# A change to a kernel

A Trainium2 kernel in Tile for eight cores. Each change is traced through the code before it is run; then its result is given, and at the end why.

## The inputs

From the reference program:

~~~python
D_MODEL = 1024
BATCH = 1
SEQ = 2048
DEPTH = 1
N_BRANCH = 4
BRANCH_W = D_MODEL // 2
DN_HEADS = 4
DN_DK = BRANCH_W // DN_HEADS
DN_DV = BRANCH_W // DN_HEADS
DN_CHUNK = 64
CONV_W = 4
GM_GROUPS = 4
GM_CH = BRANCH_W // GM_GROUPS
GM_CHUNK = 128
SW_HEADS = 8
SW_KV_HEADS = 2
SW_HD = BRANCH_W // SW_HEADS
SW_WINDOW = 128
SW_BLOCK = 128
MEM_LEN = 256
XM_HEADS = 4
XM_HD = BRANCH_W // XM_HEADS
EPS = 1e-6
NEG_INF = -1e30
IN_SPLITS = [
    3 * BRANCH_W,
    BRANCH_W,
    DN_HEADS,
    DN_HEADS,
    2 * BRANCH_W,
    BRANCH_W,
    SW_HEADS * SW_HD,
    SW_KV_HEADS * SW_HD,
    SW_KV_HEADS * SW_HD,
    BRANCH_W,
    XM_HEADS * XM_HD,
    BRANCH_W,
    N_BRANCH * D_MODEL,
]
D_IN = sum(IN_SPLITS)
kernel_name = "hybrid_parallel_gated_deltanet_gmlp_swa_memory"
_drawn_inputs = setup_float32
def setup_float32(seed: int = 0) -> dict:
    key = jax.random.key(0)
    ks = jax.random.split(key, 20)
    f32 = jnp.float32
    nrm = lambda k, shape, scale: jax.random.normal(k, shape, f32) * scale
    dt = jnp.exp(jax.random.uniform(ks[8], (DEPTH, DN_HEADS), f32,
                                    math.log(1e-3), math.log(1e-1)))
    return {
        "x": nrm(ks[0], (BATCH, SEQ, D_MODEL), 1.0),
        "mem": nrm(ks[1], (BATCH, MEM_LEN, D_MODEL), 1.0),
        "norm_pre": 1.0 + nrm(ks[2], (DEPTH, D_MODEL), 0.1),
        "norm_post": 1.0 + nrm(ks[3], (DEPTH, D_MODEL), 0.1),
        "norm_mem": 1.0 + nrm(ks[4], (DEPTH, D_MODEL), 0.1),
        "w_in": nrm(ks[5], (DEPTH, D_MODEL, D_IN), D_MODEL ** -0.5),
        "conv_w": nrm(ks[6], (DEPTH, CONV_W, 3 * BRANCH_W), CONV_W ** -0.5),
        "a_log": jnp.log(jax.random.uniform(ks[7], (DEPTH, DN_HEADS), f32, 1.0, 16.0)),
        "dt_bias": dt + jnp.log(-jnp.expm1(-dt)),
        "dn_norm": 1.0 + nrm(ks[9], (DEPTH, DN_DV), 0.1),
        "gm_norm": 1.0 + nrm(ks[10], (DEPTH, BRANCH_W), 0.1),
        "spatial_w": nrm(ks[11], (DEPTH, GM_GROUPS, GM_CHUNK, GM_CHUNK), GM_CHUNK ** -0.5),
        "spatial_b": 1.0 + nrm(ks[12], (DEPTH, GM_GROUPS, GM_CHUNK), 0.1),
        "sinks": nrm(ks[13], (DEPTH, SW_HEADS), 1.0),
        "w_mem_kv": nrm(ks[14], (DEPTH, D_MODEL, 2 * BRANCH_W), D_MODEL ** -0.5),
        "w_up": nrm(ks[15], (DEPTH, N_BRANCH, BRANCH_W, D_MODEL), BRANCH_W ** -0.5),
        "w_out": nrm(ks[16], (DEPTH, D_MODEL, D_MODEL), D_MODEL ** -0.5),
    }
def setup_float32(seed=0):
    import zlib
    import numpy as np
    out = dict(_drawn_inputs(seed))
    spreads = {}
    factors = {'norm_mem': 6.586, 'sinks': 64.0, 'dn_norm': 3.648, 'gm_norm': 8.0, 'spatial_b': 6.146}
    for name, (base, spread) in spreads.items():
        noise = np.random.default_rng([zlib.crc32(name.encode()), seed]).standard_normal(out[name].shape)
        drawn = base * np.exp(spread * noise) if base else spread * noise
        out[name] = __import__('jax').numpy.asarray(drawn.astype(out[name].dtype))
    for name, factor in factors.items():
        out[name] = (out[name] * factor).astype(out[name].dtype)
    return out
def setup_inputs():
    return {k: jnp.asarray(v).astype(jnp.bfloat16) for k, v in setup_float32(0).items()}
~~~

## The kernel

This version passes the check below. Parts that the changes do not touch are left out, as marked.

~~~python
from contextlib import ExitStack
import ml_dtypes
import numpy as np
import concourse.bass as bass
from concourse import mybir
from concourse.kernels.custom_comms.operand import get_peer_info
from concourse.libnrt import PhysicalAddress, logical_to_physical_core_id
F32 = mybir.dt.float32
BF = mybir.dt.bfloat16
U8 = mybir.dt.uint8
ALU = mybir.AluOpType
ACT = mybir.ActivationFunctionType
AX = mybir.AxisListType
EPS = 1e-6
NEG = -1e30
RG = [list(range(8))]
G0 = 5896
def input_shard_spec():
    return {"w_mem_kv": (None, None, ("core_a", "core_b", "hbm"))}
def _constants():
    p = np.arange(128)
    bf = ml_dtypes.bfloat16
# ... lines 23 to 45 left out
def kernel(tc, ins, outs):
    nc = tc.nc
    out = outs[0]
    V, S, G, T, SY = nc.vector, nc.scalar, nc.gpsimd, nc.tensor, nc.sync
# ... lines 50 to 58 left out
    PS = bass.MemoryType.PSUM
    es = ExitStack()
    with es:
        es.enter_context(tc.manual_schedule())
        cst = es.enter_context(tc.tile_pool(name="cst", bufs=1))
        wp = es.enter_context(tc.tile_pool(name="wp", bufs=5))
        act = es.enter_context(tc.tile_pool(name="act", bufs=1))
        tmp = es.enter_context(tc.tile_pool(name="tmp", bufs=2))
        pp = es.enter_context(tc.tile_pool(name="pp", bufs=1, space=PS))
        def mmb(name, shape=(128, 512), dt=F32):
            return pp.tile(list(shape), dt, name=name, tag="mm", bufs=3)
        def dnb(name, shape=(128, 512), dt=F32):
            return pp.tile(list(shape), dt, name=name, tag="dn", bufs=3)
        def axb(name, shape=(128, 512), dt=F32):
            return pp.tile(list(shape), dt, name=name, tag="ax", bufs=2)
        def t2k(name, shape, dt=BF):
            return tmp.tile(list(shape), dt, name=name, tag="t2k", bufs=4)
        warm = cst.tile([128, 512], BF, name="warm")
        V.memset(warm[:], 0.0)
        cb = cst.tile([128, 640], BF, name="cb")
        S.dma_start(out=cb[:], in_=cb_d[:, :])
        rows = cst.tile([65, 128], BF, name="rows")
        S.dma_start(out=rows[48:56, :], in_=ins["norm_pre"][0].rearrange("(k p) -> k p", p=128))
        S.preload_act_table_set("natural_log_exp_and_others")
        S.dma_start(out=rows[0:48, :], in_=ins["conv_w"][0].rearrange("j (t p) -> (j t) p", p=128))
        S.dma_start(out=rows[56:64, :], in_=ins["norm_mem"][0].rearrange("(k p) -> k p", p=128))
        S.dma_start(out=rows[64:65, :], in_=ins["dn_norm"][0:1, :])
# ... lines 86 to 88 left out
        att = es.enter_context(tc.tile_pool(name="att", bufs=1))
        early = ers.enter_context(tc.tile_pool(name="early", bufs=1))
        xt = early.tile([128, 3, 1024], BF, name="xt")
        def slab(c0, n=512):
            w = wp.tile([128, 8, n], BF, name="wslab", tag="w")
            SY.dma_start(out=w[:], in_=w_in[:, :, c0:c0 + n])
            return w
# ... lines 96 to 99 left out
        flag = cst.tile([128, 1], F32, name="flag")
        SY.dma_start(out=flag[:], in_=flag_d[bass.ds(pid * 128, 128), :])
        dtb = cst.tile([128, 4], BF, name="dtb")
        G.dma_start(out=dtb[:], in_=ins["dt_bias"][0:1, :].to_broadcast([128, 4]))
        alog = cst.tile([128, 4], BF, name="alog")
        G.dma_start(out=alog[:], in_=ins["a_log"][0:1, :].to_broadcast([128, 4]))
        e0 = cst.tile([128, 128], BF, name="e0")
        G.memset(e0[:], 0.0)
        G.memset(e0[0:1, :], 1.0)
        onesb = cst.tile([128, 128], BF, name="onesb")
        G.memset(onesb[:], 1.0 / 128.0)
        one1 = cst.tile([128, 1], BF, name="one1")
        G.memset(one1[:], 1.0)
        bsr = cst.tile([128, 512], BF, name="bsr")
        G.memset(bsr[:], 0.0)
        kz = att.tile([128, 2, 2, 384], BF, name="kz")
        G.memset(kz[:], 0.0)
        pidv = V.partition_id()
        second, third, done = [], [], set()
        pend, late = [], []
        def flush(everything=False):
            work = late[:] + pend[:]
            late.clear()
            pend.clear()
            for f in work:
                f()
            if everything and (late or pend):
                flush(True)
        cnt = {'b': 0, 's': 0, 'r': 0}
        def bulk():
            cnt['b'] += 1
            flush()
            return next(fill, None) is not None
        def step():
            cnt['s'] += 1 if second or third else 0
            if second and next(second[0], None) is None:
                second.clear()
            elif not second and third and next(third[0], None) is None:
                third.clear()
        def run(chain, odd=1):
            for r, n in enumerate(chain):
                step()
                for _ in range((odd if r % 2 else 1) if n is None else n):
                    bulk()
        wps = dnb("wps")
        for _ in range(11):
            T.matmul(wps[:], lhsT=warm[:, 0:128], rhs=warm[:], start=True, stop=True)
        ss = act.tile([128, 3], F32, name="ss")
        rr = act.tile([128, 3], F32, name="rr")
        hT = act.tile([128, 8, 384], BF, name="hT")
        pv = cst.tile([128, 65], F32, name="pv")
        convf = pv[:, 0:48].rearrange("p (j t) -> p j t", j=4)
        gpf, gmf, dnn = pv[:, 48:56], pv[:, 56:64], pv[:, 64:65]
        def xsum(t, dve=False):
            junk = t2k("junk", (128, 1024))
            if dve:
                V.scalar_tensor_tensor(out=junk[:], in0=xt[:, t, :], scalar=1.0, in1=xt[:, t, :], op0=ALU.mult, op1=ALU.mult, accum_out=ss[:, t:t + 1])
            else:
                S.activation(out=junk[:], in_=xt[:, t, :], func=ACT.Square, accum_out=ss[:, t:t + 1])
        def xrms(t):
            S.activation(out=rr[:, t:t + 1], in_=ss[:, t:t + 1], func=ACT.Ln, scale=1.0 / 1024, bias=EPS)
            S.activation(out=rr[:, t:t + 1], in_=rr[:, t:t + 1], func=ACT.Exp, scale=-0.5)
            if t == 0:
                V.tensor_mul(rr[:, 0:1], rr[:, 0:1], flag[:])
        def dummy(n):
            for _ in range(n):
                T.matmul(wps[:], lhsT=warm[:, 0:128], rhs=warm[:], start=True, stop=True)
        def xscale(t):
            V.tensor_scalar_mul(xt[:, t, :], xt[:, t, :], rr[:, t:t + 1])
# ... lines 169 to 198 left out
        def small(name, shape=(128, 2, 4)):
            return act.tile(list(shape), F32, name=name)
# ... lines 201 to 207 left out
        S.activation(out=nea[:], in_=alog[:], func=ACT.Exp)
        V.tensor_scalar_max(beta[:], bap[:, :, 0:4], -80.0)
        S.activation(out=beta[:], in_=beta[:], func=ACT.Exp, scale=-1.0)
        V.tensor_tensor(yv[:], bap[:, :, 4:8], dtb[:].unsqueeze(1).to_broadcast([128, 2, 4]), ALU.add)
        V.scalar_tensor_tensor(out=ay[:], in0=yv[:], scalar=-1.0, in1=yv[:], op0=ALU.mult, op1=ALU.max)
        S.activation(out=ay[:], in_=ay[:], func=ACT.Exp, scale=-1.0)
        S.activation(out=ay[:], in_=ay[:], func=ACT.Ln, bias=1.0)
        V.tensor_scalar_add(beta[:], beta[:], 1.0)
        V.reciprocal(beta[:], beta[:])
        V.scalar_tensor_tensor(out=sp[:], in0=yv[:], scalar=0.0, in1=ay[:], op0=ALU.max, op1=ALU.add)
        V.scalar_tensor_tensor(out=gg[:], in0=sp[:], scalar=-1.0, in1=nea[:].unsqueeze(1).to_broadcast([128, 2, 4]), op0=ALU.mult, op1=ALU.mult)
        xrms(0)
        S.preload_act_table_set("gelu_apprx_tanh_and_others")
        zs = {}
        def proj(w, i, evac, box, off=0):
            j = i % 2
            if j == 0:
                box[0] = mmb("psz", (128, 2, 256))
            ps = box[0]
            for k in range(8):
                T.matmul(ps[:, j, :], lhsT=w[:, k, off + i * 128:off + (i + 1) * 128], rhs=hT[:, k, 128:384], start=(k == 0), stop=(k == 7))
            if j == 1:
                pend.append(lambda: evac(i - 1, ps))
        def proj4(c0, evac, w=None, off=0):
            box = [None]
            if w is None:
                w = slab(c0)
            for i in range(4):
                proj(w, i, evac, box, off)
                yield 1
        def gmuv():
            yield from proj4(2056, lambda i, ps: S.activation(out=gu[:, i:i + 2, :], in_=ps[:], func=ACT.Gelu_apprx_tanh), wgu, 8)
            w = slab(2056 + 512)
            for t in range(2):
                ps = mmb("psgv")
                def evac(t=t, ps=ps):
                    S.activation(out=vn[:, t, :], in_=ps[:], func=ACT.Gelu_apprx_tanh)
                    junk = t2k("junk", (128, 512))
                    V.scalar_tensor_tensor(out=junk[:], in0=vn[:, t, :], scalar=1.0, in1=vn[:, t, :], op0=ALU.mult, op1=ALU.mult, accum_out=vs[:, t:t + 1])
# ... lines 247 to 252 left out
        vn = att.tile([128, 2, 512], BF, name="vn")
        gu = att.tile([128, 4, 256], BF, name="gu")
        vs = act.tile([128, 2], F32, name="vs")
# ... lines 256 to 264 left out
        dn = dns.enter_context(tc.tile_pool(name="dn", bufs=1))
        ghi = act.tile([128, 8], BF, name="ghi")
        glo = act.tile([128, 8], BF, name="glo")
# ... lines 268 to 270 left out
        gbc = dn.tile([128, 2, 8, 128], BF, name="gbc")
        for i, gx in enumerate((ghi, glo)):
            G.tensor_copy(gbc[:, i], gx[:].unsqueeze(2).to_broadcast([128, 8, 128]))
        Tm = dn.tile([128, 2, 4, 128], BF, name="Tm")
        TT = dn.tile([128, 2, 4, 128], BF, name="TT")
        for m in (Tm, TT):
            G.tensor_copy(m[:].rearrange("p t h c -> p (t h) c"), ident.unsqueeze(1).to_broadcast([128, 8, 128]))
        def zproj2(nm, c0):
            z = act.tile([128, 4, 256], BF, name="z" + nm)
            zs[nm] = z
            def evac(i, ps):
                th = t2k("th", (128, 2, 256))
                S.activation(out=th[:], in_=ps[:], func=ACT.Tanh, scale=0.5)
                late.append(lambda: V.scalar_tensor_tensor(out=z[:, i:i + 2, :], in0=th[:], scalar=1.0, in1=ps[:], op0=ALU.add, op1=ALU.mult))
            yield from proj4(c0, evac)
        mall = act.tile([128, 8, 256], BF, name="mall")
        qkv = dn.tile([128, 12, 256], BF, name="qkv")
        def taps(cacc, ps, ti):
            V.tensor_scalar_mul(cacc, ps[:, 0:256], convf[:, 0, ti:ti + 1])
            for j in range(1, 4):
                V.scalar_tensor_tensor(out=cacc, in0=ps[:, j:j + 256], scalar=convf[:, j, ti:ti + 1], in1=cacc, op0=ALU.mult, op1=ALU.add)
        def convmm(w, i, ps):
            for k in range(8):
                T.matmul(ps[:], lhsT=w[:, k, i * 128:(i + 1) * 128], rhs=hT[:, k, 125:384], start=(k == 0), stop=(k == 7))
        def conv(base):
            w = slab(base * 128)
            for i in range(4):
                ti = base + i
                ps = mmb("cps", (128, 259))
                convmm(w, i, ps)
                def evac(ps=ps, ti=ti):
                    cacc = t2k("cacc", (128, 256), F32)
                    taps(cacc[:], ps, ti)
                    th = t2k("th", (128, 256))
                    S.activation(out=th[:], in_=cacc[:], func=ACT.Tanh)
                    late.append(lambda: V.scalar_tensor_tensor(out=qkv[:, ti, :], in0=th[:], scalar=1.0, in1=cacc[:], op0=ALU.add, op1=ALU.mult))
                pend.append(evac)
                yield 1
        kacc = dn.tile([128, 4, 256], F32, name="kacc")
        kth = att.tile([128, 4, 256], BF, name="kth", tag="Pm", bufs=2)
        memt = att.tile([128, 2, 1024], BF, name="memt", tag="lg")
        wk = slab(512)
        for i in range(4):
            ps = dnb("kps", (128, 259))
            convmm(wk, i, ps)
            taps(kacc[:, i, :], ps, 4 + i)
            if i % 2:
                S.activation(out=kth[:, i - 1:i + 1, :], in_=kacc[:, i - 1:i + 1, :], func=ACT.Tanh)
            bulk()
            if i % 2:
                V.scalar_tensor_tensor(out=qkv[:, 3 + i:5 + i, :], in0=kth[:, i - 1:i + 1, :], scalar=1.0, in1=kacc[:, i - 1:i + 1, :], op0=ALU.add, op1=ALU.mult)
        flush(True)
        ksq = t2k("ksq", (128, 4, 256))
        V.tensor_mul(ksq[:], qkv[:, 4:8, :], qkv[:, 4:8, :])
        blk = cst.tile([128, 2, 7, 64], U8, name="blk")
        G.dma_start(out=blk[:].rearrange("p a b c -> p (a b c)"), in_=blk_d[:, :])
        G.dma_start(out=memt[:], in_=mem.rearrange("(t p) d -> p t d", p=128))
        qsw = att.tile([128, 4, 256], BF, name="qsw")
        qxm = att.tile([128, 4, 256], BF, name="qxm")
        vd = att.tile([128, 3, 2, 2, 64], BF, name="vd")
        ms2 = act.tile([128, 2], F32, name="ms2")
        gt = act.tile([128, 8, 4, 256], BF, name="gt")
        mT = act.tile([128, 8, 256], BF, name="mT")
        gmn = cst.tile([128, 512], BF, name="gmn")
        wsn = cst.tile([128, 4, 128], BF, name="wsn")
        sw0 = cst.tile([128, 256], BF, name="sw0")
        sinks = cst.tile([128, 8], BF, name="sinks")
        sinkf = act.tile([128, 8], F32, name="sinkf")
        gpost = cst.tile([128, 1024], BF, name="gpost")
        def memkv():
            memT = att.tile([128, 8, 256], BF, name="memT", tag="PTm")
            for t in range(2):
                junk = t2k("junk", (128, 1024))
                S.activation(out=junk[:], in_=memt[:, t, :], func=ACT.Square, accum_out=ms2[:, t:t + 1])
            S.activation(out=ms2[:], in_=ms2[:], func=ACT.Ln, scale=1.0 / 1024, bias=EPS)
            S.activation(out=ms2[:], in_=ms2[:], func=ACT.Exp, scale=-0.5)
            S.activation(out=vs[:], in_=vs[:], func=ACT.Ln, scale=1.0 / 512, bias=EPS)
            S.activation(out=vs[:], in_=vs[:], func=ACT.Exp, scale=-0.5)
            for t in range(2):
                V.tensor_scalar_mul(memt[:, t, :], memt[:, t, :], ms2[:, t:t + 1])
            yield 1
            yield 1
            wm = wp.tile([128, 8, 128], BF, name="wm", tag="w")
            SY.dma_start(out=wm[:], in_=ins["w_mem_kv"][0].rearrange("(k p) n -> p k n", p=128))
            yield 1
            yield 1
            for t in range(2):
                tp = axb("tpm", (128, 8, 128), BF)
                for k in range(8):
                    T.transpose(tp[:, k, :], memt[:, t, k * 128:(k + 1) * 128], ident)
                V.tensor_tensor(memT[:, :, t * 128:(t + 1) * 128], tp[:], gmf.unsqueeze(2).to_broadcast([128, 8, 128]), ALU.mult)
                yield 1
            yield 1
            mps = axb("mps", (128, 256))
            for k in range(8):
                T.matmul(mps[:], lhsT=wm[:, k, :], rhs=memT[:, k, :], start=(k == 0), stop=(k == 7))
            mkv = act.tile([128, 256], BF, name="mkv")
            S.copy(mkv[:], mps[:])
            with tc.collective(replica_groups=RG, shared_outs=[mall[:]], sems=1) as cc:
                (recv,) = cc.sems
                inc = cc.remote_dma_broadcast_einops(mall[:], mkv[:], remote_sem=recv, repeat="R p f -> S p R f")
                cc.wait_inc(recv, inc, acquire=[mall[:]])
            yield 1
        def swkv():
            w = slab(4104, 256)
            ps = mmb("psk", (128, 384))
            for k in range(8):
                T.matmul(ps[:], lhsT=w[:, k, 0:128], rhs=hT[:, k, :], start=(k == 0), stop=(k == 7))
            def ek():
                for kv in range(2):
                    for par in range(2):
                        S.copy(kz[par * 64:par * 64 + 64, kv, par, :], ps[kv * 64:kv * 64 + 64, :])
            pend.append(ek)
            yield 1
            ps2 = mmb("psv", (128, 3, 128))
            for t in range(3):
                for k in range(8):
                    T.matmul(ps2[:, t, :], lhsT=hT[:, k, t * 128:(t + 1) * 128], rhs=w[:, k, 128:256], start=(k == 0), stop=(k == 7))
            def ev():
                for r_ in range(2):
                    S.copy(vd[:, :, :, r_, :], ps2[:].rearrange("p t (v c) -> p t v c", v=2))
            pend.append(ev)
            yield 1
        def gmlp():
# ... lines 395 to 397 left out
            wsT = att.tile([128, 4, 128], BF, name="wsT")
# ... lines 399 to 413 left out
        def gate(n):
            for hf in range(2):
                yield from proj4(G0 + n * 1024 + hf * 512, lambda i, ps: S.activation(out=gt[:, hf * 4 + i:hf * 4 + i + 2, n, :], in_=ps[:], func=ACT.Tanh, scale=0.5))
        def swa():
            V.tensor_copy(sinkf[:], sinks[:])
            PTc = att.tile([128, 2, 2, 4, 2, 128], BF, name="PTc")
            for t in range(2):
                msk = sw0[:] if t == 0 else cb[:, 384:640]
                for i2 in range(2):
                    lg = att.tile([128, 4, 256], F32, name="lg", tag="lg")
                    mx = tmp.tile([128, 4], F32, name="mx")
                    sm_ = tmp.tile([128, 4], F32, name="sm_")
                    es_ = tmp.tile([128, 4], F32, name="es_")
                    sk = sinkf[:, i2 * 4:i2 * 4 + 4]
                    for i in range(2):
                        ps = axb("pss", (128, 2, 256))
                        for par in range(2):
                            T.matmul(ps[:, par, :], lhsT=qsw[:, i2 * 2 + i, t * 128:(t + 1) * 128], rhs=kz[:, i2, par, t * 128:t * 128 + 256], start=True, stop=True)
                        for par in range(2):
                            h = i * 2 + par
                            V.tensor_tensor_reduce(out=lg[:, h, :], in0=ps[:, par, :], in1=msk, scale=1.0, scalar=sk[:, h:h + 1], op0=ALU.add, op1=ALU.max, accum_out=mx[:, h:h + 1])
                        if i == 0:
                            yield 1
                    V.tensor_sub(es_[:], sk, mx[:])
                    V.tensor_scalar_mul(mx[:], mx[:], -1.0)
                    yield 1
                    Pm = att.tile([128, 4, 256], BF, name="Pm", tag="Pm", bufs=2)
                    for h in range(4):
                        S.activation(out=Pm[:, h, :], in_=lg[:, h, :], func=ACT.Exp, bias=mx[:, h:h + 1], accum_out=sm_[:, h:h + 1])
                    S.activation(out=es_[:], in_=es_[:], func=ACT.Exp)
                    yield 1
                    V.tensor_add(sm_[:], sm_[:], es_[:])
                    V.reciprocal(sm_[:], sm_[:])
                    for h in range(4):
                        V.tensor_scalar_mul(Pm[:, h, :], Pm[:, h, :], sm_[:, h:h + 1])
                    yield 1
                    tp = axb("tps", (128, 2, 2, 2, 128), BF)
                    for b in range(2):
                        for i in range(2):
                            for par in range(2):
                                T.transpose(tp[:, b, i, par, :], Pm[:, i * 2 + par, b * 128:(b + 1) * 128], ident)
                    S.copy(PTc[:, t, :, i2 * 2:i2 * 2 + 2, :, :].rearrange("p b i r q -> p b (i r q)"), tp[:].rearrange("p b i r q -> p b (i r q)"))
                    yield 1
            while "c" not in done:
                yield 1
            for i in range(4):
                ps = axb("pso", (128, 2, 2, 128))
                for t in range(2):
                    for b in range(2):
                        T.matmul(ps[:, t].rearrange("p r q -> p (r q)"), lhsT=vd[:, t + b, i // 2].rearrange("p r c -> p (r c)"), rhs=PTc[:, t, b, i].rearrange("p r q -> p (r q)"), start=(b == 0), stop=(b == 1))
                for par in range(2):
                    pr = slice(par * 64, par * 64 + 64)
                    z = zs["c"][pr, i, :].rearrange("p (t q) -> p t q", t=2)
                    V.scalar_tensor_tensor(out=z, in0=ps[pr, :, par, :], scalar=0.5, in1=z, op0=ALU.mult, op1=ALU.mult)
                yield 1
        def xm():
            mv = att.tile([128, 2, 512], BF, name="mv")
# ... lines 471 to 476 left out
            PTm = att.tile([128, 2, 4, 256], BF, name="PTm", tag="PTm")
            xsc = 128.0 ** -0.5
            for t in range(2):
                Pm = att.tile([128, 4, 256], BF, name="Pmm", tag="Pm", bufs=2)
                mx = tmp.tile([128, 4], F32, name="mxm")
                sm_ = tmp.tile([128, 4], F32, name="smm")
# ... lines 483 to 515 left out
        def load_up(n):
            wu = wp.tile([128, 4, 1024], BF, name="wup", tag="w")
            SY.dma_start(out=wu[:], in_=ins["w_up"][0, n].rearrange("(c p) d -> p c d", p=128))
            wup[n] = wu
        yb = {1: "b", 2: "c", 3: "m", 0: "a"}
        def up(n, t=None):
            if n not in wup:
                load_up(n)
            step_d, ts_ = (2, slice(0, 256)) if t is None else (4, slice(t * 128, (t + 1) * 128))
            for d in range(0, 8, step_d):
                ps = mmb("psu", (128, step_d, 512 // step_d))
                for j in range(step_d):
                    for c in range(4):
                        T.matmul(ps[:, j, :], lhsT=wup[n][:, c, (d + j) * 128:(d + j + 1) * 128], rhs=zs[yb[n]][:, c, ts_], start=(c == 0), stop=(c == 3))
                def evac(ps=ps, d=d):
                    m, g = mT[:, d:d + step_d, ts_], gt[:, d:d + step_d, n, ts_]
                    if n == 1:
                        V.scalar_tensor_tensor(out=m, in0=g, scalar=1.0, in1=ps[:], op0=ALU.add, op1=ALU.mult)
                    else:
                        pr = t2k("pr", (128, step_d, 512 // step_d))
                        V.scalar_tensor_tensor(out=pr[:], in0=g, scalar=1.0, in1=ps[:], op0=ALU.add, op1=ALU.mult)
                        V.tensor_add(m, m, pr[:])
                pend.append(evac)
                yield 1
        def both(a, b, na=1, nb=1):
            live = True
            while live:
                live = False
                for g, m in ((a, na), (b, nb)):
                    for _ in range(m):
                        v = next(g, None)
                        if v is not None:
                            live = True
                            yield v
        def bulk_stream():
            G.dma_start(out=gmn[:], in_=ins["gm_norm"][0:1, :].to_broadcast([128, 512]))
            G.dma_start(out=wsn[:], in_=ins["spatial_w"][0].rearrange("g p q -> p g q"))
            G.dma_start(out=bsr[0:1, :], in_=ins["spatial_b"][0:1].rearrange("o g p -> o (g p)"))
            SY.dma_start(out=sw0[:], in_=sw0_d[bass.ds(pid * 128, 128), :])
            G.dma_start(out=sinks[:], in_=ins["sinks"][0:1, :].to_broadcast([128, 8]))
            G.dma_start(out=gpost[:], in_=ins["norm_post"][0:1, :].to_broadcast([128, 1024]))
            yield from proj4(3592, lambda i, ps: S.mul(qsw[:, i:i + 2, :], ps[:], 0.125))
            yield from swkv()
            flush(True)
            second.append(memkv())
            yield from proj4(4872, lambda i, ps: S.copy(qxm[:, i:i + 2, :], ps[:]))
            flush(True)
            S.preload_act_table_set("exp_and_others")
            third.append(attn())
            yield from both(conv(8), gate(1), 1, 2)
            flush(True)
            done.add("v")
            yield from zproj2("b", 3080)
            flush(True)
            done.add("b")
            yield from both(conv(0), gate(2), 1, 2)
            flush(True)
            done.add("q")
            yield from zproj2("c", 4360)
            flush(True)
            done.add("c")
            yield from zproj2("m", 5384)
            flush(True)
            done.add("m")
            yield from gate(3)
            yield from zproj2("a", 1536)
            yield from gate(0)
            print('MS up2',cnt,bool(second),bool(third))
            while second or third:
                step()
            print('MS up2 go',cnt)
            yield from up(1)
            yield from up(2)
            yield from up(3, 0)
        def attn():
            sw = swa()
            for _ in range(6):
                yield next(sw)
            def rest():
                while "b" not in done:
                    yield 1
                yield from gmlp()
                yield from xm()
            yield from both(sw, rest())
        fill = bulk_stream()
        qs = act.tile([128, 4, 256], BF, name="qs")
        aT = act.tile([128, 2, 4, 128], BF, name="aT")
        uw = act.tile([128, 2, 4, 256], BF, name="uw")
        Qt = act.tile([128, 2, 4, 128], BF, name="Qt")
        A0, A0T, A1T, B0 = (act.tile([128, 4, 128], BF, name=n) for n in ("A0", "A0T", "A1T", "B0"))
        xch = act.tile([128, 2, 4, 128], BF, name="xch")
        lk, ff, rk, irk, eg = small("lk"), small("ff"), small("rk"), small("irk"), small("eg")
        bc, nb, dl, kdl = small("bc"), small("nb"), small("dl"), small("kdl")
        def chain():
# ... lines 610 to 616 left out
            S.activation(out=lk[:], in_=sm[:, 0:8].rearrange("p (t h) -> p t h", t=2), func=ACT.Ln, bias=EPS)
            S.activation(out=rk[:], in_=lk[:], func=ACT.Exp, scale=-0.5)
            S.activation(out=irk[:], in_=lk[:], func=ACT.Exp, scale=0.5)
            gcv = sm[:, 8:16].rearrange("p (t h) -> p t h", t=2)
            S.activation(out=eg[:], in_=gcv, func=ACT.Exp)
            V.scalar_tensor_tensor(out=ff[:], in0=lk[:], scalar=0.5, in1=gcv, op0=ALU.mult, op1=ALU.add)
            V.tensor_mul(bc[:], beta[:], rk[:])
            V.tensor_scalar_mul(nb[:], bc[:], -1.0)
            yield None
            EB = dn.tile([128, 2, 4, 128], BF, name="EB")
            DD = dn.tile([128, 2, 4, 128], BF, name="DD")
            for t in range(2):
# ... lines 629 to 632 left out
                V.tensor_sub(kdl[:, t, :], gB[:, :, 127], ff[:, t, :])
                Dx = t2k("Dx", (128, 4, 128), F32)
                for h in range(4):
                    V.scalar_tensor_tensor(out=Dx[:, h, :], in0=gB[:, h, :], scalar=ff[:, t, h:h + 1], in1=decay, op0=ALU.subtract, op1=ALU.add)
                S.activation(out=EB[:, t], in_=gB[:], func=ACT.Exp)
                S.activation(out=dl[:, t, :], in_=gB[:, :, 127], func=ACT.Exp)
                yield None
                S.activation(out=DD[:, t], in_=Dx[:], func=ACT.Exp)
            S.activation(out=kdl[:], in_=kdl[:], func=ACT.Exp)
            Nn = dn.tile([128, 2, 4, 128], BF, name="Nn")
            for t in range(2):
                ts_ = slice(t * 128, (t + 1) * 128)
                kk = dnb("kk", (128, 4, 128))
                for h in range(4):
                    T.matmul(kk[:, h, :], lhsT=qkv[:, 4 + h, ts_], rhs=qkv[:, 4 + h, ts_], start=True, stop=True)
                for h in range(4):
                    V.scalar_tensor_tensor(out=Nn[:, t, h, :], in0=kk[:, h, :], scalar=nb[:, t, h:h + 1], in1=DD[:, t, h, :], op0=ALU.mult, op1=ALU.mult)
                yield None
            kd = dn.tile([128, 2, 4, 128], BF, name="kd")
            vk = dn.tile([128, 2, 4, 2, 128], BF, name="vk")
            def side():
                bcst = lambda a, t: a[:, t, :].unsqueeze(2).to_broadcast([128, 4, 128])
                for t in range(2):
                    kt = axb("kt", (128, 4, 128), BF)
                    for h in range(4):
                        T.transpose(kt[:, h, :], qkv[:, 4 + h, t * 128:(t + 1) * 128], ident)
                    V.tensor_tensor(vk[:, t, :, 1, :], kt[:], bcst(eg, t), ALU.mult)
                    V.tensor_tensor(kd[:, t], kt[:], bcst(kdl, t), ALU.mult)
                    yield 1
                while "v" not in done:
                    yield 1
                for t in range(2):
                    kt = axb("vt", (128, 4, 128), BF)
                    for h in range(4):
                        T.transpose(kt[:, h, :], qkv[:, 8 + h, t * 128:(t + 1) * 128], ident)
                    V.tensor_tensor(vk[:, t, :, 0, :], kt[:], bcst(irk, t), ALU.mult)
                    yield 1
                while "q" not in done:
                    yield 1
                for t in range(2):
                    ts_ = slice(t * 128, (t + 1) * 128)
                    kq = axb("kq", (128, 4, 128))
                    for h in range(4):
                        T.matmul(kq[:, h, :], lhsT=qkv[:, 4 + h, ts_], rhs=qkv[:, h, ts_], start=True, stop=True)
                    V.tensor_mul(aT[:, t], kq[:], DD[:, t])
                    yield 1
                S.activation(out=qs[:], in_=qkv[:, 0:4, :], func=ACT.Square, scale=0.128)
                G.tensor_mul(EB[:].rearrange("p t h c -> p h t c"), EB[:].rearrange("p t h c -> p h t c"), qkv[:, 0:4, :].rearrange("p h (t c) -> p h t c", t=2))
                yield 1
            sd = side()
            def half(ap, b, which):
                return ap.rearrange("p h (n two b) -> p h n two b", two=2, b=b)[:, :, :, which, :]
            def predicate(dst, src, b, lv, which):
                m = blk[:, which, lv, :].rearrange("p (n b) -> p n b", b=b)
                V.copy_predicated(half(dst, b, which), m.unsqueeze(1).to_broadcast([128, 4, 64 // b, b]), src)
            Yt = {}
            for lv in range(7):
                b = 1 << lv
                for t in range(2):
# ... lines 692 to 697 left out
                    else:
                        Yt[t] = dn.tile([128, 4, 128], BF, name="Y", bufs=2)
# ... lines 700 to 705 left out
                for t in range(2):
                    Y = Yt[t]
                    Z = dnb("Z", (128, 2, 4, 64))
# ... lines 709 to 714 left out
                    predicate(TT[:, t], Z[:, 1].rearrange("p h (n b) -> p h n b", b=b), b, lv, 1)
                    yield None
            while next(sd, None) is not None:
                yield None
            for t in range(2):
                for hp in range(2):
                    up_ = dnb("up_", (128, 2, 256))
                    for j in range(2):
                        h = hp * 2 + j
                        T.matmul(up_[:, j, :], lhsT=TT[:, t, h, :], rhs=vk[:, t, h].rearrange("p a c -> p (a c)"), start=True, stop=True)
                    V.tensor_tensor(uw[:, t, hp * 2:hp * 2 + 2, :], up_[:], bc[:, t, hp * 2:hp * 2 + 2].unsqueeze(2).to_broadcast([128, 2, 256]), ALU.mult)
                yield None
            for hp in range(2):
                m0 = dnb("m0", (128, 2, 256))
                for j in range(2):
                    h = hp * 2 + j
                    T.matmul(m0[:, j, :], lhsT=kd[:, 0, h, :], rhs=uw[:, 0, h, :], start=True, stop=True)
                S.copy(B0[:, hp * 2:hp * 2 + 2, :], m0[:, :, 0:128])
                for j in range(2):
                    h = hp * 2 + j
                    V.scalar_tensor_tensor(out=A0[:, h, :], in0=ident, scalar=dl[:, 0, h:h + 1], in1=m0[:, j, 128:256], op0=ALU.mult, op1=ALU.subtract)
            m1 = dnb("m1", (128, 4, 128))
# ... lines 737 to 750 left out
            for t in range(2):
                aw = dnb("aw", (128, 4, 128))
                for h in range(4):
                    T.matmul(aw[:, h, :], lhsT=uw[:, t, h, 128:256], rhs=aT[:, t, h, :], start=True, stop=True)
                V.tensor_sub(Qt[:, t], EB[:, t], aw[:])
            m1 = dnb("m1", (128, 4, 128))
            for h in range(4):
                T.matmul(m1[:, h, :], lhsT=uw[:, 0, h, 128:256], rhs=kd[:, 0, h, :], start=True, stop=True)
            for h in range(4):
                V.scalar_tensor_tensor(out=A0T[:, h, :], in0=ident, scalar=dl[:, 0, h:h + 1], in1=m1[:, h, :], op0=ALU.mult, op1=ALU.subtract)
        for _ in range(4):
            bulk()
        run(chain(), 2)
        print('MS',0,cnt,bool(second),bool(third))
        dns.close()
        exs = ExitStack()
        ex = exs.enter_context(tc.tile_pool(name="ex", bufs=1))
        xall = ex.tile([128, 8, 1024], BF, name="xall")
# ... lines 769 to 772 left out
        Sall = ex.tile([128, 8, 512], BF, name="Sall")
        G.memset(Sall[:, 0, :], 0.0)
        for _ in range(8):
            step()
            bulk()
        Sin = act.tile([128, 2, 512], BF, name="Sin")
# ... lines 779 to 800 left out
        wo = []
        for hf in range(2):
            wo_ = wp.tile([128, 4, 1024], BF, name="wo", tag="w")
            SY.dma_start(out=wo_[:], in_=ins["w_out"][0].rearrange("(k p) d -> p k d", p=128)[:, hf * 4:hf * 4 + 4, :])
            wo.append(wo_)
        xr = act.tile([128, 2, 1024], BF, name="xr")
# ... lines 807 to 843 left out
        fin = es.enter_context(tc.tile_pool(name="fin", bufs=1))
        every = fin.tile([128, 2, 8, 1024], BF, name="every")
        res = act.tile([128, 2, 1024], BF, name="res")
        ov = out[0].rearrange("(r t p) d -> t p r d", t=2, p=128)
        groups = ((1, 2), (4, 5), (3, 6), (7,))
        cc = es.enter_context(tc.collective(replica_groups=RG, shared_outs=[every[:]], sems=8))
        rms = {}
        def out_mm(t):
            po = [(axb if t == 0 else mmb)("pof") for _ in range(2)]
            fs = act.tile([128, 2], F32, name="fs", bufs=2)
            junk = t2k("junk", (128, 1024))
            for hf in range(2):
                for k in range(8):
                    T.matmul(po[hf][:], lhsT=mT[:, k, t * 128:(t + 1) * 128], rhs=wo[k // 4][:, k % 4, hf * 512:(hf + 1) * 512], start=(k == 0), stop=(k == 7))
                S.activation(out=junk[:, hf * 512:hf * 512 + 512], in_=po[hf][:], func=ACT.Square, accum_out=fs[:, hf:hf + 1])
            rms[t] = po, fs
        def out_norm(t):
            po, fs = rms[t]
            V.tensor_scalar(fs[:, 0:1], fs[:, 0:1], 0.25 / 1024, EPS, op0=ALU.mult, op1=ALU.add)
            S.activation(out=fs[:, 1:2], in_=fs[:, 1:2], func=ACT.Ln, scale=0.25 / 1024, bias=fs[:, 0:1])
            S.activation(out=fs[:, 1:2], in_=fs[:, 1:2], func=ACT.Exp, scale=-0.5, bias=float(np.log(0.5)))
            ro = t2k("ro", (128, 1024))
            S.activation(out=ro[:, 512:1024], in_=po[1][:], func=ACT.Copy, scale=fs[:, 1:2])
            V.scalar_tensor_tensor(out=ro[:, 0:512], in0=po[0][:], scalar=fs[:, 1:2], in1=gpost[:, 0:512], op0=ALU.mult, op1=ALU.mult)
            V.tensor_mul(ro[:, 512:1024], ro[:, 512:1024], gpost[:, 512:1024])
            V.tensor_add(res[:, t, :], ro[:], xr[:, t, :])
        def deliver(t):
            for arm in tc.SwitchCoreId([mybir.EngineType.Pool, mybir.EngineType.SP]):
                rank, node = arm.logical % 8, arm.pa.node_id
                first = arm.logical - rank
                root = PhysicalAddress.from_phys(logical_to_physical_core_id(first, node), node_id=node)
                if rank:
                    to = get_peer_info(arm.pa, root)
                    cc.remote_dma(every[:, t, rank, :], res[:, t, :], remote_sem=cc.sems[t * 4 + [rank in g for g in groups].index(True)], pid=to.peer_pid, routing_id=to.peer_routing_id, dma_engine_mask=to.peer_dma_mask)
                else:
                    if t == 0:
                        cc.wait_entry_barrier(synchronizes=[every[:]])
                    SY.dma_start(out=ov[t][:, 0, :], in_=res[:, t, :])
                    for i, g in enumerate(groups):
                        total = 0
                        for r in g:
                            peer = PhysicalAddress.from_phys(logical_to_physical_core_id(first + r, node), node_id=node)
                            total += bin(get_peer_info(peer, arm.pa).peer_dma_mask).count("1")
                        cc.wait_inc(cc.sems[t * 4 + i], total, acquire=[every[:, t, r, :] for r in g])
                        st = g[-1] - g[0] if len(g) > 1 else 1
                        sl = slice(g[0], g[-1] + 1, st)
                        SY.dma_start(out=ov[t][:, sl, :], in_=every[:, t, sl, :])
# ... lines 891 to 907 left out
~~~

## The check

Each version is built for the chip and then run in the instruction-level simulator with its race detector on. The run must end, and the outputs must be finite and agree with the reference within bounds. A version can fail by a data race, a semaphore race, a deadlock, NaN or inf, wrong values, a read of memory that it has not written, or a refusal by the build. The simulator fills memory that was never written with NaN and refuses most reads of bytes that still belong to an earlier tile. Tile gives a tile its slot at its first write; tiles of one tag take their slots in the order in which the code first writes them, while other ready work may be reordered; a deadlock over slots is found when the kernel is built.

## Change 1, to the kernel above

~~~diff
--- before.py
+++ after.py
@@ -61,7 +61,7 @@
     with es:
         es.enter_context(tc.manual_schedule())
         cst = es.enter_context(tc.tile_pool(name="cst", bufs=1))
-        wp = es.enter_context(tc.tile_pool(name="wp", bufs=5))
+        wp = es.enter_context(tc.tile_pool(name="wp", bufs=6))
         act = es.enter_context(tc.tile_pool(name="act", bufs=1))
         tmp = es.enter_context(tc.tile_pool(name="tmp", bufs=2))
         pp = es.enter_context(tc.tile_pool(name="pp", bufs=1, space=PS))
@@ -72,7 +72,7 @@
         def axb(name, shape=(128, 512), dt=F32):
             return pp.tile(list(shape), dt, name=name, tag="ax", bufs=2)
         def t2k(name, shape, dt=BF):
-            return tmp.tile(list(shape), dt, name=name, tag="t2k", bufs=4)
+            return tmp.tile(list(shape), dt, name=name, tag="t2k", bufs=5)
         warm = cst.tile([128, 512], BF, name="warm")
         V.memset(warm[:], 0.0)
         cb = cst.tile([128, 640], BF, name="cb")
@@ -132,14 +132,13 @@
             return next(fill, None) is not None
         def step():
             cnt['s'] += 1 if second or third else 0
-            if second and next(second[0], None) is None:
-                second.clear()
-            elif not second and third and next(third[0], None) is None:
-                third.clear()
-        def run(chain, odd=1):
+            for g in (second, third):
+                if g and next(g[0], None) is None:
+                    g.clear()
+        def run(chain, pace=(1,)):
             for r, n in enumerate(chain):
                 step()
-                for _ in range((odd if r % 2 else 1) if n is None else n):
+                for _ in range(pace[r % len(pace)] if n is None else n):
                     bulk()
         wps = dnb("wps")
         for _ in range(11):
@@ -286,9 +285,10 @@
         mall = act.tile([128, 8, 256], BF, name="mall")
         qkv = dn.tile([128, 12, 256], BF, name="qkv")
         def taps(cacc, ps, ti):
-            V.tensor_scalar_mul(cacc, ps[:, 0:256], convf[:, 0, ti:ti + 1])
             for j in range(1, 4):
                 V.scalar_tensor_tensor(out=cacc, in0=ps[:, j:j + 256], scalar=convf[:, j, ti:ti + 1], in1=cacc, op0=ALU.mult, op1=ALU.add)
+        def tap0(cacc, ps, ti):
+            S.activation(out=cacc, in_=ps[:, 0:256], func=ACT.Copy, scale=convf[:, 0, ti:ti + 1])
         def convmm(w, i, ps):
             for k in range(8):
                 T.matmul(ps[:], lhsT=w[:, k, i * 128:(i + 1) * 128], rhs=hT[:, k, 125:384], start=(k == 0), stop=(k == 7))
@@ -300,10 +300,13 @@
                 convmm(w, i, ps)
                 def evac(ps=ps, ti=ti):
                     cacc = t2k("cacc", (128, 256), F32)
-                    taps(cacc[:], ps, ti)
-                    th = t2k("th", (128, 256))
-                    S.activation(out=th[:], in_=cacc[:], func=ACT.Tanh)
-                    late.append(lambda: V.scalar_tensor_tensor(out=qkv[:, ti, :], in0=th[:], scalar=1.0, in1=cacc[:], op0=ALU.add, op1=ALU.mult))
+                    tap0(cacc[:], ps, ti)
+                    def rest():
+                        taps(cacc[:], ps, ti)
+                        th = t2k("th", (128, 256))
+                        S.activation(out=th[:], in_=cacc[:], func=ACT.Tanh)
+                        late.append(lambda: V.scalar_tensor_tensor(out=qkv[:, ti, :], in0=th[:], scalar=1.0, in1=cacc[:], op0=ALU.add, op1=ALU.mult))
+                    late.append(rest)
                 pend.append(evac)
                 yield 1
         kacc = dn.tile([128, 4, 256], F32, name="kacc")
@@ -313,6 +316,7 @@
         for i in range(4):
             ps = dnb("kps", (128, 259))
             convmm(wk, i, ps)
+            tap0(kacc[:, i, :], ps, 4 + i)
             taps(kacc[:, i, :], ps, 4 + i)
             if i % 2:
                 S.activation(out=kth[:, i - 1:i + 1, :], in_=kacc[:, i - 1:i + 1, :], func=ACT.Tanh)
@@ -346,6 +350,7 @@
             S.activation(out=ms2[:], in_=ms2[:], func=ACT.Exp, scale=-0.5)
             S.activation(out=vs[:], in_=vs[:], func=ACT.Ln, scale=1.0 / 512, bias=EPS)
             S.activation(out=vs[:], in_=vs[:], func=ACT.Exp, scale=-0.5)
+            done.add("ln")
             for t in range(2):
                 V.tensor_scalar_mul(memt[:, t, :], memt[:, t, :], ms2[:, t:t + 1])
             yield 1
@@ -557,9 +562,11 @@
             yield from proj4(3592, lambda i, ps: S.mul(qsw[:, i:i + 2, :], ps[:], 0.125))
             yield from swkv()
             flush(True)
+            yield from proj4(4872, lambda i, ps: S.copy(qxm[:, i:i + 2, :], ps[:]))
             second.append(memkv())
-            yield from proj4(4872, lambda i, ps: S.copy(qxm[:, i:i + 2, :], ps[:]))
             flush(True)
+            while "ln" not in done:
+                yield 1
             S.preload_act_table_set("exp_and_others")
             third.append(attn())
             yield from both(conv(8), gate(1), 1, 2)
@@ -583,14 +590,13 @@
             print('MS up2',cnt,bool(second),bool(third))
             while second or third:
                 step()
+                yield 0
             print('MS up2 go',cnt)
             yield from up(1)
             yield from up(2)
             yield from up(3, 0)
         def attn():
             sw = swa()
-            for _ in range(6):
-                yield next(sw)
             def rest():
                 while "b" not in done:
                     yield 1
@@ -622,7 +628,7 @@
             V.scalar_tensor_tensor(out=ff[:], in0=lk[:], scalar=0.5, in1=gcv, op0=ALU.mult, op1=ALU.add)
             V.tensor_mul(bc[:], beta[:], rk[:])
             V.tensor_scalar_mul(nb[:], bc[:], -1.0)
-            yield None
+            yield 2
             EB = dn.tile([128, 2, 4, 128], BF, name="EB")
             DD = dn.tile([128, 2, 4, 128], BF, name="DD")
             for t in range(2):
@@ -636,7 +642,7 @@
                     V.scalar_tensor_tensor(out=Dx[:, h, :], in0=gB[:, h, :], scalar=ff[:, t, h:h + 1], in1=decay, op0=ALU.subtract, op1=ALU.add)
                 S.activation(out=EB[:, t], in_=gB[:], func=ACT.Exp)
                 S.activation(out=dl[:, t, :], in_=gB[:, :, 127], func=ACT.Exp)
-                yield None
+                yield 2
                 S.activation(out=DD[:, t], in_=Dx[:], func=ACT.Exp)
             S.activation(out=kdl[:], in_=kdl[:], func=ACT.Exp)
             Nn = dn.tile([128, 2, 4, 128], BF, name="Nn")
@@ -647,7 +653,7 @@
                     T.matmul(kk[:, h, :], lhsT=qkv[:, 4 + h, ts_], rhs=qkv[:, 4 + h, ts_], start=True, stop=True)
                 for h in range(4):
                     V.scalar_tensor_tensor(out=Nn[:, t, h, :], in0=kk[:, h, :], scalar=nb[:, t, h:h + 1], in1=DD[:, t, h, :], op0=ALU.mult, op1=ALU.mult)
-                yield None
+                yield 2
             kd = dn.tile([128, 2, 4, 128], BF, name="kd")
             vk = dn.tile([128, 2, 4, 2, 128], BF, name="vk")
             def side():
@@ -722,7 +728,8 @@
                     for j in range(2):
                         h = hp * 2 + j
                         T.matmul(up_[:, j, :], lhsT=TT[:, t, h, :], rhs=vk[:, t, h].rearrange("p a c -> p (a c)"), start=True, stop=True)
-                    V.tensor_tensor(uw[:, t, hp * 2:hp * 2 + 2, :], up_[:], bc[:, t, hp * 2:hp * 2 + 2].unsqueeze(2).to_broadcast([128, 2, 256]), ALU.mult)
+                    for j in range(2):
+                        S.activation(out=uw[:, t, hp * 2 + j, :], in_=up_[:, j, :], func=ACT.Copy, scale=bc[:, t, hp * 2 + j:hp * 2 + j + 1])
                 yield None
             for hp in range(2):
                 m0 = dnb("m0", (128, 2, 256))
@@ -758,9 +765,9 @@
                 T.matmul(m1[:, h, :], lhsT=uw[:, 0, h, 128:256], rhs=kd[:, 0, h, :], start=True, stop=True)
             for h in range(4):
                 V.scalar_tensor_tensor(out=A0T[:, h, :], in0=ident, scalar=dl[:, 0, h:h + 1], in1=m1[:, h, :], op0=ALU.mult, op1=ALU.subtract)
-        for _ in range(4):
+        for _ in range(5):
             bulk()
-        run(chain(), 2)
+        run(chain(), (1, 2, 1, 1))
         print('MS',0,cnt,bool(second),bool(third))
         dns.close()
         exs = ExitStack()
@@ -852,9 +859,11 @@
             po = [(axb if t == 0 else mmb)("pof") for _ in range(2)]
             fs = act.tile([128, 2], F32, name="fs", bufs=2)
             junk = t2k("junk", (128, 1024))
+            for kh in range(2):
+                for hf in range(2):
+                    for k in range(kh * 4, kh * 4 + 4):
+                        T.matmul(po[hf][:], lhsT=mT[:, k, t * 128:(t + 1) * 128], rhs=wo[k // 4][:, k % 4, hf * 512:(hf + 1) * 512], start=(k == 0), stop=(k == 7))
             for hf in range(2):
-                for k in range(8):
-                    T.matmul(po[hf][:], lhsT=mT[:, k, t * 128:(t + 1) * 128], rhs=wo[k // 4][:, k % 4, hf * 512:(hf + 1) * 512], start=(k == 0), stop=(k == 7))
                 S.activation(out=junk[:, hf * 512:hf * 512 + 512], in_=po[hf][:], func=ACT.Square, accum_out=fs[:, hf:hf + 1])
             rms[t] = po, fs
         def out_norm(t):
@@ -864,9 +873,14 @@
             S.activation(out=fs[:, 1:2], in_=fs[:, 1:2], func=ACT.Exp, scale=-0.5, bias=float(np.log(0.5)))
             ro = t2k("ro", (128, 1024))
             S.activation(out=ro[:, 512:1024], in_=po[1][:], func=ACT.Copy, scale=fs[:, 1:2])
-            V.scalar_tensor_tensor(out=ro[:, 0:512], in0=po[0][:], scalar=fs[:, 1:2], in1=gpost[:, 0:512], op0=ALU.mult, op1=ALU.mult)
-            V.tensor_mul(ro[:, 512:1024], ro[:, 512:1024], gpost[:, 512:1024])
-            V.tensor_add(res[:, t, :], ro[:], xr[:, t, :])
+            if t == 0:
+                S.activation(out=ro[:, 0:512], in_=po[0][:], func=ACT.Copy, scale=fs[:, 1:2])
+                G.tensor_mul(ro[:], ro[:], gpost[:])
+                G.tensor_add(res[:, t, :], ro[:], xr[:, t, :])
+            else:
+                V.scalar_tensor_tensor(out=ro[:, 0:512], in0=po[0][:], scalar=fs[:, 1:2], in1=gpost[:, 0:512], op0=ALU.mult, op1=ALU.mult)
+                V.tensor_mul(ro[:, 512:1024], ro[:, 512:1024], gpost[:, 512:1024])
+                V.tensor_add(res[:, t, :], ro[:], xr[:, t, :])
         def deliver(t):
             for arm in tc.SwitchCoreId([mybir.EngineType.Pool, mybir.EngineType.SP]):
                 rank, node = arm.logical % 8, arm.pa.node_id
~~~

### Trace

1. The diff in order:
   - `wp` goes from `bufs=5` to 6. A slab of the default width is 8×512×2 = 8192 B per partition, so this adds at least 8 KiB.
   - `t2k` goes from `bufs=4` to 5, adding 2 KiB.
   - `step()` now advances `second` and `third` in the same call; `run` takes a `pace` tuple.
   - `taps` loses its tap 0, and `tap0` does it on ScalarE (reads PSUM `ps`, writes `cacc` or `kacc`).
   - The conv `evac` is split over one more flush (tags `mm`, `t2k`).
   - `kps` gets a `tap0` call.
   - `memkv` sets `done.add("ln")`.
   - `bulk_stream` runs `proj4(4872)` before appending `memkv`, then waits for "ln" before appending `attn()`.
   - The tail drain loop gains `yield 0`.
   - `attn` loses its six leading `yield next(sw)`.
   - Three chain yields become 2, with new head and pace counts.
   - `uw` is evacuated by ScalarE, one `j` at a time.
   - `out_mm` matmuls run K-half first.
   - `out_norm(0)` moves its multiply and add to GpSimd.

2. Space: about 10 KiB is added. The total needs tiles from left-out lines, so it cannot be formed. The page gives about 208 KiB usable per partition; this stays unresolved.

3. `tap0`: is `ACT.Copy` with a per-partition scale legal from PSUM? The kernel already has `S.activation(out=ro[:, 512:1024], in_=po[1][:], func=ACT.Copy, scale=fs[:, 1:2])`, and `convf[:, 0, ti:ti+1]` is an fp32 [128,1] slice. `cacc` is F32 in SBUF. Its first write is now `tap0`, which comes before `taps` reads it as `in1`. For `kacc`, `tap0(kacc[:, i, :], ps, 4 + i)` stands directly before `taps`. Values are as before.

4. Conv flush order. `flush` copies `late + pend`, clears both, then runs the copy. Suppose conv item 0 is issued in bulk 1. Bulk 2 runs `evac` (`tap0`, and appends `rest` to `late`). Bulk 3 runs `rest` (three taps, `th`, Tanh, and appends the product). Bulk 4 runs the product. `flush(True)` recurses until both lists are empty, so `qkv` is written before `done.add("v")`. As for `mm` slots, `both(conv, gate, 1, 2)` gives conv ps A in bulk 1, gate ps B in bulk 2, and A's last read in bulk 3. At most two are held out of three. For `t2k`, one `cacc` and one `th` are live, plus a `Dx` across a yield and short `junk` tiles, within five. No cycle arises here.

5. `uw`: each `up_[:, j, :]` is scaled by `bc[:, t, h:h+1]`, the same factor that the broadcast gave. The output `uw[:, t, h, :]` has 256 columns, matching.

6. `out_mm`: `po[0]` and `po[1]` are separate tiles, hence separate banks. Interleaving two open groups is therefore safe: the Trainium skill's PSUM page says `first_mm` clears bits only over its own bank. The `start` at k=0 and `stop` at k=7 each still occur once per group, and the Squares come after both.

7. `out_norm(0)`: the GpSimd operands `ro`, `gpost`, `xr`, `res` are all SBUF, and both PSUM reads stay on ScalarE. Legal.

8. `step()`. Formerly `elif not second and third` kept `attn` from starting until `memkv` was exhausted. Now both advance together. Which resources do they share? `memt` is `tag="lg"` with pool `bufs=1`, and `swa`'s `lg` has the same tag: one 4096 B slot (2×1024×2 against 4×256×4). Both use `axb`, tag "ax", `bufs=2`. So who finishes with `memt` before `lg` is first written?

9. `memkv` advances by hand:
   - N1: Squares, Ln, Exp, `done.add("ln")`, scaling of `memt`, yield.
   - N2: bare yield.
   - N3: `wm` load.
   - N4: bare yield.
   - N5: `tpm` t=0, transposes of `memt[:, 0]`.
   - N6: `tpm` t=1, transposes of `memt[:, 1]`, the last reads of `memt`.

   `memt` can thus be released only after N6.

10. When does `attn` begin? `while "ln" not in done: yield 1` ends at the first bulk after N1. That bulk reaches `third.append(attn())`. Each chain round that yields None runs at least one bulk (pace 1, 2, 1, 1), so the append falls in N1's own round. The next `step()` runs N2, then the first `swa` portion: `pss` #1 (ax) and `V.tensor_tensor_reduce(out=lg[:, h, :], ...)`, the first write of `lg`. The step after runs N3, then `pss` #2 (ax) and the other two reductions. Then N4 with a portion that reads `lg`. Hidden chain yields could only help if several were 0; the printed ones are 2 or None.

11. Can the first `lg` write go ahead? Its slot is held by `memt`, first written by `G.dma_start(out=memt[:], ...)` much earlier, and `memt`'s last readers are the N5 and N6 transposes, traced later than `lg`'s write. So `lg` waits for those transposes. Could they be issued ahead while VectorE waits? Their destination `tpm` needs an "ax" slot. The "ax" tiles first written before it include `pss` #1 and `pss` #2. Each is read by a reduction into `lg`, so neither frees before `lg` has its slot. With `bufs=2`, `tpm` waits for a `pss`, `pss` waits for `lg`, `lg` waits for `memt`, and `memt` waits for the transpose into `tpm`. The cycle closes whatever else is reordered. In queue order it is plainer still: the VectorE queue stops at the `lg` reduction and chain work behind it stops too.

12. Does the "ln" wait or the other shared tag change this? "ln" orders the activation tables (the preload after `memkv`'s Ln and Exp), not the `memt` slot. `memT`/`PTm` is a looser case: `xm` starts only after "b" and `gmlp`, long after `memkv`. The removed six `yield next(sw)` only changed pairing with `rest()`. The tail `yield 0` returns through `bulk`, and `0 is not None`, so the stream is not ended by it.

13. Weighing: the slot cycle over "lg" and "ax" is certain on the printed order and is found when the kernel is built. The space growth is an open possibility that could be met at the build too. The conv split, `uw`, `out_mm` and GpSimd changes hold. The forecast is a deadlock over tile slots.

Verdict before the run: it deadlocks (chance of passing: 6 in 100).

### Result

The version deadlocked.

~~~text
concourse.bass_interp.DeadlockException: Deadlock detected!
Tile psz_736 (needed by I-737, InstMatmult from kernel.py::227) is waiting for a slot of tag 'mm' of pool 'pp' (bufs=3); all of that tag's slots are held by cps_657, cps_714, psz_670.
Tile wslab_1078 (needed by I-1079, InstDMACopy from kernel.py::94) is waiting for a slot of tag 'w' of pool 'wp' (bufs=6); all of that tag's slots are held by wm_732, wslab_1048, wslab_655, wslab_668, wslab_809, wslab_952.
Tile lg_690 (needed by I-697, InstCustomDveAnt from kernel.py::439) is waiting for a slot of tag 'lg' (without tag= or offset=, a tile's tag is its name) of pool 'att' (bufs=1); all of that tag's slots are held by memt_330.
If the tiles on a line above must be live at the same time, raise bufs= for their tag or give some of them another tag.
Core 0, ins I-698, InstCustomDveAnt from kernel.py::439 deadlocked waiting for instruction I-697, InstCustomDveAnt from kernel.py::439 to start in instruction I-698
Core 0, ins I-699, InstTensorScalarPtr from kernel.py::289 deadlocked waiting for instruction I-698, InstCustomDveAnt from kernel.py::439 to start in instruction I-699
Core 0, ins I-700, InstTensorScalarPtr from kernel.py::289 deadlocked waiting for instruction I-699, InstTensorScalarPtr from kernel.py::289 to complete in instruction I-700
Core 0, ins I-701, InstTensorScalarPtr from kernel.py::289 deadlocked waiting for instruction I-700, InstTensorScalarPtr from kernel.py::289 to complete in instruction I-701
Core 0, ins I-703, InstActivation from kernel.py::307 deadlocked waiting for instruction I-701, InstTensorScalarPtr from kernel.py::289 to complete in instruction I-703
Core 0, ins I-712, InstTensorScalarPtr from kernel.py::308 deadlocked waiting for instruction I-701, InstTensorScalarPtr from kernel.py::289 to complete in instruction I-712
[cut]
~~~

## Trying a fix

Steps 8 to 11 found this. I-697 at line 439 first writes lg_690, whose one "lg" slot memt_330 holds. VectorE stops there, as I-698 to I-701 show. The "mm" and "w" lines fit queues stopped behind it; the rest is cut.

~~~diff
--- before.py
+++ after.py
@@ -366,4 +366,5 @@
                 V.tensor_tensor(memT[:, :, t * 128:(t + 1) * 128], tp[:], gmf.unsqueeze(2).to_broadcast([128, 8, 128]), ALU.mult)
                 yield 1
+            done.add("memt")
             yield 1
             mps = axb("mps", (128, 256))
@@ -597,4 +598,6 @@
             yield from up(3, 0)
         def attn():
+            while "memt" not in done:
+                yield 1
             sw = swa()
             def rest():
~~~

Both transposes of memt are now traced before swa writes lg, so the slot is released ahead of its next claim. memkv still advances in every step, so the new wait ends. The collective is traced before rest() first runs. Open risks are the roughly 10 KiB of added space and a later start of swa, which may overlap xm in the left-out lines over "lg" or "Pm". The printed tags fit, so passing is more likely. Chance of passing: 66 in 100.

The patched version passed the check.

The run confirms that `memt`'s slot is now released before `lg` claims it; it was not run on a chip. The patch cures the fault and gives up only the overlap of `swa`'s first portions with N2 to N6 of `memkv`: `done.add("memt")` runs in N7, and `swa` starts in that same step. "Both transposes of memt" are two groups of eight. The forecast's risk over `xm` rested on left-out lines, and neither it nor the space stopped this version.

## Why change 1 failed

With a single buffer, a tile waits for its tag's slot until the holder's last use, here a read, and that read must not depend on the waiting write or on anything queued behind it; the message's slot lines show the first half. Before the change, `elif not second and third` held `attn` back until `memkv` ended, so every read of `memt` was traced before `swa` first wrote `lg`. The patched version restores that order for this tile alone.

On a chip. The build stops while the instructions are being ordered, so no program exists and nothing reaches a chip.

The trace in hindsight. The forecast was right. Steps 8, 9 and 11 decided it: `lg` waits on `memt`, whose transposes come later.
Step 10, "The step after runs N3, then `pss` #2", is false: `both(sw, rest())` gives that turn to `rest`'s bare yield, so `pss` #2 falls with N4; `psz_736`, four ids after `wm_732`, fits this. "N4 with a portion that reads `lg`" falls with it. Both `pss` tiles still come before `tpm`.
Step 4, "At most two are held out of three", holds in traced order, but the message shows three held once VectorE has stopped.
Steps 11 and 13 close over "ax"; the printed slot lines show no "ax" waiter, only 'mm', 'w' and 'lg'. The transposes, traced after I-737, likely sit behind that matmul on TensorE, which would close the circle through 'mm' first.
Step 7, "both PSUM reads stay on ScalarE", is false: `po[0]` was read by VectorE before the change.
Step 2's space doubt is settled: the patched version keeps both raised counts.

To carry over. When a change lets two generators advance together that formerly ran one after the other, list the tags they share, those with a single buffer first. For a tag with a single buffer, on every interleaving, either the earlier tile's last use is traced before the later tile's first write, or that use must not depend on the waiting write or on anything queued behind it.
